# A change to a kernel

A Trainium2 kernel in Tile. Each change is traced through the code before it is run; then its result is given, and at the end why.

## The inputs

From the reference program:

~~~python
D_MODEL = 1024
BATCH = 1
SEQ = 1024
DEPTH = 1
CHUNK = 64
GLA_HEADS = 4
GLA_DK = D_MODEL // 2 // GLA_HEADS
GLA_DV = D_MODEL // GLA_HEADS
GLA_QK = GLA_HEADS * GLA_DK
GLA_V = GLA_HEADS * GLA_DV
GLA_GATE_RANK = 16
GLA_TAU = 16.0
SGU_GROUPS = 4
SGU_BLOCK = 128
SGU_WIDTH = D_MODEL
SGU_DG = SGU_WIDTH // SGU_GROUPS
D_FF = -(-8 * D_MODEL // (3 * 256)) * 256
EPS = 1e-6
IN_SPLITS = (GLA_QK, GLA_QK, GLA_V, GLA_V, GLA_GATE_RANK,
             SGU_WIDTH, SGU_WIDTH, D_MODEL, D_MODEL)
D_IN = int(sum(IN_SPLITS))
IN_OFFSETS = tuple(int(o) for o in np.cumsum(IN_SPLITS)[:-1])
kernel_name = "hybrid_gla_sgu_swiglu_sandwich"
_drawn_inputs = setup_inputs
def setup_inputs(seed: int = 0) -> dict:
    key = jax.random.key(seed)
    ks = jax.random.split(key, 20)
    L = DEPTH
    nrm = jax.random.normal
    def gain(k, shape):
        return 1.0 + 0.05 * nrm(k, shape, jnp.float32)
    return {
        "x": nrm(ks[0], (BATCH, SEQ, D_MODEL), jnp.float32),
        "norm_pre_mix": gain(ks[1], (L, D_MODEL)),
        "w_in": nrm(ks[2], (L, D_MODEL, D_IN), jnp.float32) * D_MODEL ** -0.5,
        "w_gate_up": nrm(ks[3], (L, GLA_GATE_RANK, GLA_QK), jnp.float32) * GLA_GATE_RANK ** -0.5,
        "b_gate": 0.01 * nrm(ks[4], (L, GLA_QK), jnp.float32),
        "gla_norm": gain(ks[5], (L, GLA_HEADS, GLA_DV)),
        "sgu_ln_g": gain(ks[6], (L, SGU_GROUPS, SGU_DG)),
        "sgu_ln_b": 0.02 * nrm(ks[7], (L, SGU_GROUPS, SGU_DG), jnp.float32),
        "w_spatial": nrm(ks[8], (L, SGU_GROUPS, SGU_BLOCK, SGU_BLOCK), jnp.float32) * SGU_BLOCK ** -0.5,
        "b_spatial": 1.0 + 0.02 * nrm(ks[9], (L, SGU_GROUPS, SGU_BLOCK), jnp.float32),
        "w_branch_gla": nrm(ks[10], (L, GLA_V, D_MODEL), jnp.float32) * GLA_V ** -0.5,
        "w_branch_sgu": nrm(ks[11], (L, SGU_WIDTH, D_MODEL), jnp.float32) * SGU_WIDTH ** -0.5,
        "w_out": nrm(ks[12], (L, D_MODEL, D_MODEL), jnp.float32) * D_MODEL ** -0.5,
        "norm_post_mix": gain(ks[13], (L, D_MODEL)),
        "norm_pre_ffn": gain(ks[14], (L, D_MODEL)),
        "w_ffn_in": nrm(ks[15], (L, D_MODEL, 2 * D_FF), jnp.float32) * D_MODEL ** -0.5,
        "w_ffn_out": nrm(ks[16], (L, D_FF, D_MODEL), jnp.float32) * D_FF ** -0.5,
        "norm_post_ffn": gain(ks[17], (L, D_MODEL)),
    }
def setup_inputs(seed=0):
    import zlib
    import numpy as np
    out = dict(_drawn_inputs(seed))
    spreads = {}
    factors = {}
    for name, (base, spread) in spreads.items():
        noise = np.random.default_rng([zlib.crc32(name.encode()), seed]).standard_normal(out[name].shape)
        drawn = base * np.exp(spread * noise) if base else spread * noise
        out[name] = __import__('jax').numpy.asarray(drawn.astype(out[name].dtype))
    for name, factor in factors.items():
        out[name] = (out[name] * factor).astype(out[name].dtype)
    return out
~~~

## The kernel

This version passes the check below.

~~~python
from contextlib import ExitStack
import concourse.bass as bass
import concourse.tile as tile
from concourse import mybir
from concourse.masks import make_identity
from concourse._compat import with_exitstack
F32 = mybir.dt.float32
F32R = mybir.dt.float32r
AF = mybir.ActivationFunctionType
ALU = mybir.AluOpType
PSUM = bass.MemoryType.PSUM
DRAM = bass.MemoryType.DRAM
P = 128
D = 1024
S = 1024
KT = D // P
NT = S // P
HEADS = 4
DK = 128
DV = 256
DFF = 2816
NF = DFF // P
EPS = 1e-6
OQ, OK, OV, OR, OA, OU, OSV, OG1, OG2 = 0, 512, 1024, 2048, 3072, 3088, 4112, 5136, 6160
@with_exitstack
def hybrid_block(ctx, tc, I, out):
    nc = tc.nc
    x = I["x"][0]
    w_in = I["w_in"][0]
    cst = ctx.enter_context(tc.tile_pool(name="cst", bufs=1))
    pa = ctx.enter_context(tc.tile_pool(name="pa", bufs=14))
    pw = ctx.enter_context(tc.tile_pool(name="pw", bufs=4))
    pr = ctx.enter_context(tc.tile_pool(name="pr", bufs=4))
    pl = ctx.enter_context(tc.tile_pool(name="pl", bufs=2))
    px = ctx.enter_context(tc.tile_pool(name="px", bufs=11))
    py = ctx.enter_context(tc.tile_pool(name="py", bufs=2))
    pst = ctx.enter_context(tc.tile_pool(name="pst", bufs=3))
    pm = ctx.enter_context(tc.tile_pool(name="pm", bufs=8))
    ps = ctx.enter_context(tc.tile_pool(name="ps", bufs=4, space=PSUM))
    pt = ctx.enter_context(tc.tile_pool(name="pt", bufs=4, space=PSUM))
    pd = ctx.enter_context(tc.tile_pool(name="pd", bufs=1, space=DRAM))
    def dram(name, shape):
        return pd.tile(shape, F32, tag=name, name=name)
    kd_d = dram("kd_d", [HEADS, P, S])
    u_d = dram("u_d", [KT, P, S])
    o_d = dram("o_d", [KT, P, S])
    g1_d = dram("g1_d", [KT, P, S])
    g2_d = dram("g2_d", [KT, P, S])
    yg_d = dram("yg_d", [KT, P, S])
    ys_d = dram("ys_d", [KT, P, S])
    m_d = dram("m_d", [KT, P, S])
    x1_d = dram("x1_d", [NT, P, D])
    f_d = dram("f_d", [2, NF, P, 512])
    def big(dt, name):
        return pa.tile([P, 4, 512], dt, tag="A", name=name)
    def slot(name, shape=(P, 1024), dt=F32):
        return px.tile(list(shape), dt, tag="X", name=name)
    def load(name, src, shape=(P, 1024)):
        t = pl.tile(list(shape), F32, tag="L", name=name)
        nc.sync.dma_start(out=t, in_=src)
        return t
    def bank(name):
        return ps.tile([P, 512], F32, tag="mm", name=name)
    def tbank(name):
        return pt.tile([P, 512], F32, tag="tp", name=name)
    def small(name, shape):
        return pm.tile(shape, F32, tag="m", name=name)
    def split(hi, lo, src):
        nc.scalar.activation(hi, src, AF.Copy)
        nc.vector.tensor_tensor(out=lo, in0=src, in1=hi, op=ALU.subtract)
    def by4(t):
        return t.rearrange("p (a b) -> p a b", a=4)
    def gain(name):
        return load(f"gain_{name}", I[name][0][None, :].broadcast_to([P, 1024]))
    mhalf = cst.tile([P, 8], F32, name="mhalf")
    nc.gpsimd.memset(mhalf, -0.5)
    ident = cst.tile([P, P], F32, name="ident")
    make_identity(nc, ident)
    def power(rs):
        nc.gpsimd.tensor_tensor(out=rs, in0=rs, in1=mhalf[:, : rs.shape[-1]], op=ALU.pow)
    def rsqrt_mean(ss, n, name):
        rs = small(f"rs_{name}", [P, ss.shape[-1]])
        nc.vector.tensor_scalar(out=rs, in0=ss, scalar1=1.0 / n, scalar2=EPS, op0=ALU.mult, op1=ALU.add)
        power(rs)
        return rs
    def prod3(acc, lh, ll, rh, rl, first, last, onto=False):
        nc.tensor.matmul(acc, lhsT=lh, rhs=rh, start=first, stop=False, skip_group_check=onto)
        nc.tensor.matmul(acc, lhsT=lh, rhs=rl, start=False, stop=False, skip_group_check=onto)
        nc.tensor.matmul(acc, lhsT=ll, rhs=rh, start=False, stop=last, skip_group_check=onto)
    class Background:
        def __init__(self):
            self.tasks = []
        def add(self, gen):
            self.tasks.append(gen)
            return gen
        def step(self, n):
            while n > 0 and self.tasks:
                try:
                    next(self.tasks[0])
                    n -= 1
                except StopIteration:
                    self.tasks.pop(0)
        def need(self, gen):
            while any(t is gen for t in self.tasks):
                self.step(1)
        def drain(self):
            while self.tasks:
                self.step(1)
    bg = Background()
    class Operands:
        def __init__(self, name):
            self.name = name
            self.raw = {}
            self.hl = {}
        def quad(self, r, c):
            if (r, c) not in self.raw:
                self.raw[r, c] = big(F32, f"{self.name}raw{r}{c}")
            return self.raw[r, c]
        def put(self, m, src, cols):
            if m not in self.hl:
                self.hl[m] = (big(F32R, f"{self.name}h{m}"), big(F32R, f"{self.name}l{m}"))
            hi, lo = self.hl[m]
            split(hi[:, :, cols], lo[:, :, cols], src)
        def tile(self, row, tt):
            r = tt // 4
            cols = slice((tt % 4) * P, (tt % 4) * P + P)
            for c in range(2):
                b = tbank(f"tp_{self.name}{tt}{c}")
                for j in range(4):
                    nc.tensor.transpose(b[:, j * P : (j + 1) * P], row[:, (c * 4 + j) * P : (c * 4 + j + 1) * P], ident)
                nc.scalar.activation(self.quad(r, c)[:, :, cols], by4(b), AF.Copy)
        def sum(self, m, x, y, op, cols, eng):
            t = py.tile([P, 4, P], F32, tag="Y", name=f"{self.name}s{m}")
            eng.tensor_tensor(out=t, in0=x[:, :, cols], in1=y[:, :, cols], op=op)
            self.put(m, t, cols)
        def second(self, tt):
            cols = slice((tt % 4) * P, (tt % 4) * P + P)
            self.put(4, self.raw[1, 1][:, :, cols], cols)
            self.sum(2, self.raw[1, 0], self.raw[1, 1], ALU.add, cols, nc.vector)
        def first(self, tt):
            cols = slice((tt % 4) * P, (tt % 4) * P + P)
            self.put(3, self.raw[0, 0][:, :, cols], cols)
        def sum5(self, tt):
            cols = slice((tt % 4) * P, (tt % 4) * P + P)
            self.sum(5, self.raw[0, 0], self.raw[0, 1], ALU.add, cols, nc.vector)
        def sum1(self, tt):
            cols = slice((tt % 4) * P, (tt % 4) * P + P)
            self.sum(1, self.raw[0, 0], self.raw[1, 1], ALU.add, cols, nc.gpsimd)
        def rest(self):
            a11, a12, a21, a22 = self.raw[0, 0], self.raw[0, 1], self.raw[1, 0], self.raw[1, 1]
            s7 = [slot(f"{self.name}s7{i}", (P, 2, 512)) for i in range(2)]
            self.last = nc.gpsimd.tensor_tensor(out=a21, in0=a21, in1=a11, op=ALU.subtract)
            for i in range(2):
                two = slice(2 * i, 2 * i + 2)
                nc.vector.tensor_tensor(out=s7[i], in0=a12[:, two], in1=a22[:, two], op=ALU.subtract)
            hi, lo = big(F32R, f"{self.name}h6"), big(F32R, f"{self.name}l6")
            self.hl[6] = (hi, lo)
            for i in range(2):
                two = slice(2 * i, 2 * i + 2)
                split(hi[:, two], lo[:, two], a21[:, two])
            hi, lo = big(F32R, f"{self.name}h7"), big(F32R, f"{self.name}l7")
            self.hl[7] = (hi, lo)
            for i in range(2):
                two = slice(2 * i, 2 * i + 2)
                split(hi[:, two], lo[:, two], s7[i])
            self.raw = {}
    ORDER = (4, 2, 3, 5, 1, 6, 7)
    class Pair:
        def __init__(self, name, W, c0, c1, done):
            self.name, self.W, self.c0, self.c1, self.done = name, W, c0, c1, done
            self.w = {}
            self.raw = None
            self.park = {}
            self.out = [None, None]
        def fetch(self):
            self.raw = []
            for k in range(2):
                t = pr.tile([P, 4, 256], F32, tag="raw", name=f"raw_{self.name}{k}")
                rows = self.W[k * 512 : (k + 1) * 512, :].rearrange("(k p) c -> p k c", p=P)
                if self.c1 == self.c0 + P:
                    nc.sync.dma_start(out=t, in_=rows[:, :, self.c0 : self.c0 + 256])
                else:
                    nc.sync.dma_start(out=t[:, :, 0:P], in_=rows[:, :, self.c0 : self.c0 + P])
                    nc.sync.dma_start(out=t[:, :, P:256], in_=rows[:, :, self.c1 : self.c1 + P])
                self.raw.append(t)
        def prepare(self, m):
            a, b = self.raw
            w11, w12, w21, w22 = a[:, :, 0:P], a[:, :, P:256], b[:, :, 0:P], b[:, :, P:256]
            ops = {2: (w11,), 5: (w22,), 4: (w21, w11, ALU.subtract), 3: (w12, w22, ALU.subtract),
                   1: (w11, w22, ALU.add), 6: (w11, w12, ALU.add), 7: (w21, w22, ALU.add)}[m]
            src = ops[0]
            if len(ops) == 3:
                src = py.tile([P, 4, P], F32, tag="Y", name=f"wsum_{self.name}{m}")
                nc.vector.tensor_tensor(out=src, in0=ops[0], in1=ops[1], op=ops[2])
            w = pw.tile([P, 2, 4, P], F32R, tag="w", name=f"w_{self.name}{m}")
            split(w[:, 0], w[:, 1], src)
            self.w[m] = w
        def product(self, m, A):
            hi, lo = A.hl[m]
            w = self.w.pop(m)
            base = {6: 3, 7: 1}.get(m)
            acc = self.park[base, "bank"] if base else bank(f"{self.name}_m{m}")
            for k in range(4):
                prod3(acc, w[:, 0, k], w[:, 1, k], hi[:, k], lo[:, k], base is None and k == 0, k == 3, base is not None)
            self.collect(m, acc)
        def collect(self, m, acc):
            pk = self.park
            T1, T2 = slice(0, 512), slice(512, 1024)
            def emit(col, half, in0, in1):
                if self.out[col] is None:
                    self.out[col] = slot(f"{self.name}_o{col}")
                o = self.out[col][:, T2 if half else T1]
                nc.vector.tensor_tensor(out=o, in0=in0, in1=in1, op=ALU.add)
                self.done(self, col, half, o)
            if m == 4:
                pk["a"] = slot(f"{self.name}_pa", (P, 2, 512))
                nc.scalar.activation(pk["a"][:, 0], acc, AF.Copy)
            elif m == 2:
                nc.scalar.activation(pk["a"][:, 1], acc, AF.Copy)
                emit(0, 1, acc, pk["a"][:, 0])
            elif m == 3:
                pk[3, "bank"] = acc
            elif m == 5:
                pk["b"] = slot(f"{self.name}_pb", (P, 2, 512))
                nc.scalar.activation(pk["b"][:, 0], acc, AF.Copy)
                emit(1, 0, pk[3, "bank"], pk["b"][:, 0])
                nc.vector.tensor_tensor(out=pk["a"][:, 0], in0=pk["a"][:, 0], in1=pk["b"][:, 0], op=ALU.subtract)
            elif m == 1:
                pk[1, "bank"] = acc
                nc.scalar.activation(pk["b"][:, 1], acc, AF.Copy)
                nc.vector.tensor_tensor(out=pk["b"][:, 1], in0=pk["b"][:, 1], in1=pk["a"][:, 1], op=ALU.subtract)
            elif m == 6:
                emit(1, 1, acc, pk["b"][:, 1])
            elif m == 7:
                emit(0, 0, acc, pk["a"][:, 0])
                self.park = None
    LEAD = 2
    class Stream:
        def __init__(self, pairs, A, twin):
            self.A = A
            self.todo = []
            self.hold = 11 if twin else 0
            if twin:
                a, b = pairs[:2]
                for g in ((4, 2), (3,), (5,)):
                    self.todo += [(p, m) for p in (a, b) for m in g]
                self.todo += [(p, m) for m in (1, 6, 7) for p in (a, b)]
                pairs = pairs[2:]
            for p in pairs:
                self.todo += [(p, m) for m in ORDER]
            self.order = []
            for p, _ in self.todo:
                if p not in self.order:
                    self.order.append(p)
            self.at = 0
            self.ready = 0
            self.fetched = 0
        def fetch(self, n):
            while self.fetched < min(n, len(self.order)):
                self.order[self.fetched].fetch()
                self.fetched += 1
        def prepare(self, n):
            while self.ready < min(n, len(self.todo)):
                p, m = self.todo[self.ready]
                self.fetch(self.order.index(p) + 1)
                p.prepare(m)
                self.ready += 1
        def run(self, n=None, fill=0):
            end = len(self.todo) if n is None else min(len(self.todo), self.at + n)
            while self.at < end:
                p, m = self.todo[self.at]
                self.prepare(self.at + 1 + LEAD)
                if self.at >= self.hold:
                    self.fetch(self.order.index(p) + 2)
                p.product(m, self.A)
                self.at += 1
                bg.step(fill)
    ones = cst.tile([P, 1], F32, name="ones")
    nc.vector.memset(ones, 1.0)
    zero = cst.tile([P, 1], F32, name="zero")
    nc.vector.memset(zero, 0.0)
    later = cst.tile([P, P], F32, name="later")
    nc.gpsimd.memset(later, 0.0)
    nc.gpsimd.memset(later[0:64, 0:64], 1.0 / 16)
    nc.gpsimd.memset(later[64:128, 64:128], 1.0 / 16)
    nc.gpsimd.affine_select(out=later, in_=later, pattern=[[-1, P]], compare_op=ALU.is_gt, fill=0.0, base=0,
                            channel_multiplier=1)
    laterr = cst.tile([P, P], F32R, name="laterr")
    nc.vector.tensor_copy(laterr, later)
    chunks = cst.tile([P, 2], F32, name="chunks")
    nc.vector.memset(chunks, 0.0)
    nc.vector.memset(chunks[0:64, 0:1], 1.0 / 16)
    nc.vector.memset(chunks[64:128, 1:2], 1.0 / 16)
    chunksr = cst.tile([P, 2], F32R, name="chunksr")
    nc.vector.tensor_copy(chunksr, chunks)
    decay = cst.tile([P, HEADS, NT * 2], F32, name="decay")
    vecs = cst.tile([P, 24], F32, name="vecs")
    ln_g, ln_b, gn = vecs[:, 0:8], vecs[:, 8:16], vecs[:, 16:24]
    A = Operands("a")
    def norm_tile(tt):
        xt = xts[tt]
        a = slot(f"a_{tt}")
        ss = small(f"ss_{tt}", [P, 1])
        nc.scalar.activation(a, xt, AF.Square, accum_out=ss)
        rs = rsqrt_mean(ss, D, f"a{tt}")
        nc.vector.scalar_tensor_tensor(out=a, in0=xt, scalar=rs, in1=g_pre, op0=ALU.mult, op1=ALU.mult)
        A.tile(a, tt)
    def store(dst, t):
        nc.gpsimd.dma_start(out=dst, in_=t)
    def to_dram(func, dst, base):
        def done(p, col, half, o):
            nc.scalar.activation(o, o, func)
            if (col, half) in ((0, 0), (1, 1)):
                store(dst[base + col], p.out[col])
        return done
    heads = [dict() for _ in range(HEADS)]
    groups = [dict() for _ in range(4)]
    def kq_done(h):
        def done(p, col, half, o):
            if col == 1:
                nc.scalar.activation(o, o, AF.Copy, scale=DK ** -0.5)
            if (col, half) == (0, 0):
                heads[h]["k"], heads[h]["q"] = p.out
                heads[h]["kt"] = bg.add(k_rows(h))
        return done
    def v_done(h):
        def done(p, col, half, o):
            if (col, half) == (0, 0):
                heads[h]["vT"] = p.out
                heads[h]["scan"] = bg.add(scan(h))
        return done
    def r_done(h):
        def done(p, col, half, o):
            nc.scalar.activation(o, o, AF.Silu)
            if (col, half) in ((0, 0), (1, 1)):
                bg.need(heads[h]["scan"])
                t = load(f"ot_{h}{col}", o_d[h * 2 + col])
                nc.vector.tensor_tensor(out=t, in0=t, in1=p.out[col], op=ALU.mult)
                store(yg_d[h * 2 + col], t)
        return done
    def sv_done(g):
        def done(p, col, half, o):
            nc.scalar.activation(o, o, AF.Gelu_apprx_tanh)
            if (col, half) == (0, 0):
                groups[g]["vT"] = p.out
                bg.add(spatial(g))
        return done
    def low_rank():
        with tc.issue_after(A.last.ins):
            wa = slot("wa", (P, KT, 16))
            nc.gpsimd.dma_start(out=wa, in_=w_in[:, OA : OA + 16].rearrange("(k p) c -> p k c", p=P))
            wah = slot("wah", (P, KT, 64), F32R)
            nc.gpsimd.tensor_copy(wah, zero.broadcast_to([P, KT * 64]).rearrange("p (k c) -> p k c", k=KT))
            al = slot("al", (96, S))
            nc.gpsimd.memset(al[64:96, :], 1.0)
            wg = slot("wg", (96, 512))
            nc.gpsimd.memset(wg, 0.0)
            nc.gpsimd.dma_start(out=wg[0:16, :], in_=I["w_gate_up"][0])
            nc.gpsimd.dma_start(out=wg[32:48, :], in_=I["w_gate_up"][0])
            nc.gpsimd.dma_start(out=wg[64:65, :], in_=I["b_gate"][0:1, :])
            vr = slot("vr", (24, P))
            nc.gpsimd.dma_start(out=vr[0:8], in_=I["sgu_ln_g"][0].rearrange("g (c p) -> (g c) p", p=P))
            nc.gpsimd.dma_start(out=vr[8:16], in_=I["sgu_ln_b"][0].rearrange("g (c p) -> (g c) p", p=P))
            nc.gpsimd.dma_start(out=vr[16:24], in_=I["gla_norm"][0].rearrange("g (c p) -> (g c) p", p=P))
        split(wah[:, :, 0:16], wah[:, :, 32:48], wa)
        b = tbank("vecT")
        nc.tensor.transpose(b[:, 0:24], vr, ident[0:24, 0:24])
        nc.vector.tensor_copy(vecs, b[:, 0:24])
        for half in range(2):
            acc = bank(f"al_{half}")
            terms = ((3, 0), (7, 1), (4, 1)) if half == 0 else ((6, 0), (3, 0), (4, 1))
            n = 0
            for m, c in terms:
                hi, lo = A.hl[m]
                for k in range(4):
                    for part in (hi, lo):
                        nc.tensor.matmul(acc[0:64], lhsT=wah[:, c * 4 + k, :], rhs=part[:, k], start=n == 0,
                                         stop=n == 23)
                        n += 1
            nc.scalar.activation(al[0:64, half * 512 : half * 512 + 512], acc[0:64], AF.Copy)
        return al, wg
    def decays(al, wg):
        lh = slot("lh", (P, 1024), F32R)
        ll = slot("ll", (P, 1024), F32R)
        e = slot("e")
        for h in range(HEADS):
            lgs = []
            for q in range(2):
                lg = tbank(f"lg_{h}{q}")
                lgs.append(lg)
                for j in range(4):
                    tt = q * 4 + j
                    nc.tensor.matmul(lg[:, j * P : (j + 1) * P], lhsT=al[:, tt * P : (tt + 1) * P],
                                     rhs=wg[:, h * P : (h + 1) * P], start=True, stop=True)
                nc.scalar.activation(e[:, q * 512 : q * 512 + 512], lg, AF.Abs)
            yield
            yield
            nc.scalar.activation(e, e, AF.Exp, scale=-1.0)
            nc.scalar.activation(e, e, AF.Ln, bias=ones)
            for q in range(2):
                cols = slice(q * 512, q * 512 + 512)
                nc.vector.scalar_tensor_tensor(out=e[:, cols], in0=lgs[q], scalar=0.0, in1=e[:, cols], op0=ALU.min,
                                               op1=ALU.subtract)
            split(lh, ll, e)
            for _ in range(6):
                yield
            tot = tbank(f"tot_{h}")
            for tt in range(NT):
                for part, first in ((lh, True), (ll, False)):
                    nc.tensor.matmul(tot[:, 2 * tt : 2 * tt + 2], lhsT=part[:, tt * P : (tt + 1) * P], rhs=chunksr,
                                     start=first, stop=not first)
            nc.scalar.activation(decay[:, h], tot[:, 0 : NT * 2], AF.Exp)
            yield
            yield
            kd = slot(f"kd_{h}")
            for q in range(2):
                cols = slice(q * 512, q * 512 + 512)
                gg = tbank(f"gg_{h}{q}")
                nc.tensor.matmul(gg, lhsT=laterr, rhs=lh[:, cols], start=True, stop=False)
                nc.tensor.matmul(gg, lhsT=laterr, rhs=ll[:, cols], start=False, stop=True)
                nc.scalar.activation(kd[:, cols], gg, AF.Exp)
            store(kd_d[h], kd)
            yield
    def k_rows(h):
        bg.need(heads[0]["decays"])
        kd = load(f"kdl_{h}", kd_d[h])
        kk = slot(f"kk_{h}")
        for q in range(2):
            b = tbank(f"kt_{h}{q}")
            for j in range(4):
                tt = q * 4 + j
                nc.tensor.transpose(b[:, j * P : (j + 1) * P], heads[h]["k"][:, tt * P : (tt + 1) * P], ident)
            cols = slice(q * 512, q * 512 + 512)
            nc.vector.tensor_tensor(out=kk[:, cols], in0=b, in1=kd[:, cols], op=ALU.mult)
            yield
        heads[h]["kk"] = kk
    def scan(h):
        hd = heads[h]
        v = [None, None]
        state = None
        o = None
        def rows(half):
            v[half] = slot(f"v_{h}{half}", (P, 4, DV))
            for q in range(2):
                b = tbank(f"vt_{h}{half}{q}")
                for j in range(2):
                    tt = half * 4 + q * 2 + j
                    for c in range(2):
                        nc.tensor.transpose(b[:, (j * 2 + c) * P : (j * 2 + c + 1) * P],
                                            hd["vT"][c][:, tt * P : (tt + 1) * P], ident)
                nc.scalar.activation(v[half][:, q * 2 : q * 2 + 2, :], b.rearrange("p (a b) -> p a b", a=2), AF.Copy)
                yield
        def update(tt):
            ubs = [tbank(f"u_{h}{tt}{c}") for c in range(2)]
            for j in range(2):
                for c in range(2):
                    part = slice(c * 64, c * 64 + 64)
                    nc.tensor.matmul(ubs[c][:, j * DV : (j + 1) * DV],
                                     lhsT=hd["kk"][part, (tt + j) * P : (tt + j + 1) * P],
                                     rhs=v[(tt + j) // 4][part, (tt + j) % 4, :], start=True, stop=True)
            return ubs
        for half in range(2):
            yield from rows(half)
        on = None
        for tt in range(NT):
            if tt % 2 == 0:
                ubs = update(tt)
                yield
            sts = []
            for c in range(2):
                st = pst.tile([P, DV], F32, tag="st", name=f"st_{h}{tt}{c}")
                u = ubs[c][:, (tt % 2) * DV : (tt % 2) * DV + DV]
                if state is None:
                    nc.vector.tensor_copy(st, u)
                else:
                    i = tt * 2 + c
                    nc.vector.scalar_tensor_tensor(out=st, in0=state, scalar=decay[:, h, i : i + 1], in1=u,
                                                   op0=ALU.mult, op1=ALU.add)
                state = st
                sts.append(st)
            yield
            if tt % 2 == 0:
                o = tbank(f"o_{h}{tt}")
            oc = slice((tt % 2) * DV, (tt % 2) * DV + DV)
            for c in range(2):
                t0 = tt * P + c * 64
                nc.tensor.matmul(o[c * 64 : c * 64 + 64, oc], lhsT=hd["q"][:, t0 : t0 + 64], rhs=sts[c], start=True,
                                 stop=True)
            yield
            if tt % 4 == 0:
                on = slot(f"on_{h}{tt}", (P, 4, DV))
            if tt % 2 == 1:
                ss = small(f"sso_{h}{tt}", [P, 2])
                for j in range(2):
                    nc.scalar.activation(on[:, tt % 4 - 1 + j, :], o[:, j * DV : (j + 1) * DV], AF.Square,
                                         accum_out=ss[:, j : j + 1])
                rs = rsqrt_mean(ss, DV, f"o{h}{tt}")
                for j in range(2):
                    nc.vector.tensor_scalar(out=on[:, tt % 4 - 1 + j, :], in0=o[:, j * DV : (j + 1) * DV],
                                            scalar1=rs[:, j : j + 1], scalar2=None, op0=ALU.mult)
                yield
                yield
            if tt % 4 == 3:
                half = tt // 4
                oT = slot(f"oT_{h}{half}", (P, 2, 512))
                for c in range(2):
                    b = tbank(f"ot_{h}{half}{c}")
                    for j in range(4):
                        nc.tensor.transpose(b[:, j * P : (j + 1) * P], on[:, j, c * P : (c + 1) * P], ident)
                    nc.scalar.activation(oT[:, c], b, AF.Copy, scale=gn[:, h * 2 + c : h * 2 + c + 1])
                    yield
                store(o_d[h * 2 : h * 2 + 2, :, half * 512 : half * 512 + 512].rearrange("k p t -> p k t"), oT)
    def mixer_constants():
        wsp = slot("wsp", (P, 4, P))
        nc.sync.dma_start(out=wsp, in_=I["w_spatial"][0].rearrange("g i j -> i g j"))
        for _ in range(4):
            yield
        wT = cst.tile([P, 4, P], F32, name="wT")
        groups[0]["wT"] = wT
        b = tbank("wspT")
        for g in range(4):
            nc.tensor.transpose(b[:, g * P : (g + 1) * P], wsp[:, g], ident)
        nc.vector.tensor_copy(wT, by4(b))
        nc.vector.memset(wT[64:128, :, 0:64], 0.0)
        yield
        allone = slot("allone", (P, P))
        nc.vector.memset(allone, 1.0)
        rb = tbank("rowsum")
        nc.tensor.matmul(rb, lhsT=allone, rhs=wT.rearrange("p a b -> p (a b)"), start=True, stop=True)
        bsp = slot("bsp", (P, 4, P))
        nc.sync.dma_start(out=bsp, in_=I["b_spatial"][0:1].broadcast_to([P, 4, P]))
        bias = slot("bias", (P, 8, P))
        groups[0]["bias"] = bias
        for ct in range(8):
            g = ct // 2
            nc.vector.scalar_tensor_tensor(out=bias[:, ct], in0=rb[:, g * P : (g + 1) * P],
                                           scalar=ln_b[:, ct : ct + 1], in1=bsp[:, g], op0=ALU.mult, op1=ALU.add)
        yield
    def spatial(g):
        vT = groups[g]["vT"]
        wT, bias = groups[0]["wT"], groups[0]["bias"]
        vns = []
        for half in range(2):
            vn = slot(f"vn_{g}{half}", (P, 4, DV))
            for q in range(2):
                b = tbank(f"st_{g}{half}{q}")
                for j in range(2):
                    tt = half * 4 + q * 2 + j
                    for c in range(2):
                        nc.tensor.transpose(b[:, (j * 2 + c) * P : (j * 2 + c + 1) * P],
                                            vT[c][:, tt * P : (tt + 1) * P], ident)
                mv = small(f"mv_{g}{half}{q}", [P, 2, 2])
                bs = small(f"bs_{g}{half}{q}", [P, 2, 6])
                for j in range(2):
                    nc.vector.bn_stats(out=bs[:, j], in_=b[:, j * DV : (j + 1) * DV])
                    nc.vector.bn_aggr(out=mv[:, j], in_=bs[:, j])
                rs = small(f"rsv_{g}{half}{q}", [P, 2])
                nc.vector.tensor_scalar(out=rs, in0=mv[:, :, 1], scalar1=EPS, scalar2=None, op0=ALU.add)
                power(rs)
                for j in range(2):
                    nc.vector.tensor_scalar(out=vn[:, q * 2 + j], in0=b[:, j * DV : (j + 1) * DV],
                                            scalar1=mv[:, j, 0:1], scalar2=rs[:, j : j + 1], op0=ALU.subtract,
                                            op1=ALU.mult)
                yield
            vns.append(vn)
        for half in range(2):
            vn = vns[half]
            ut = load(f"ut_{g}{half}", u_d[g * 2 : g * 2 + 2, :, half * 512 : half * 512 + 512].rearrange("k p t -> p k t"),
                      (P, 2, 512))
            y = slot(f"ys_{g}{half}", (P, 2, 512))
            for c in range(2):
                ct = g * 2 + c
                mb = tbank(f"mx_{g}{half}{c}")
                for j in range(4):
                    nc.tensor.matmul(mb[:, j * P : (j + 1) * P], lhsT=vn[:, j, c * P : (c + 1) * P], rhs=wT[:, g],
                                     start=True, stop=True)
                nc.vector.scalar_tensor_tensor(out=by4(y[:, c]), in0=by4(mb), scalar=ln_g[:, ct : ct + 1],
                                               in1=bias[:, ct : ct + 1, :].broadcast_to([P, 4, P]), op0=ALU.mult,
                                               op1=ALU.add)
                yield
            nc.vector.tensor_tensor(out=y, in0=y, in1=ut, op=ALU.mult)
            store(ys_d[g * 2 : g * 2 + 2, :, half * 512 : half * 512 + 512].rearrange("k p t -> p k t"), y)
    def pair(kind, i):
        off, dst, func = {"su": (OU, u_d, AF.Gelu_apprx_tanh), "g1": (OG1, g1_d, AF.Sigmoid),
                          "g2": (OG2, g2_d, AF.Sigmoid), "v": (OV, None, None), "r": (OR, None, None),
                          "sv": (OSV, None, None), "kq": (OK, None, None)}[kind]
        done = {"kq": kq_done, "v": v_done, "r": r_done, "sv": sv_done}
        d = done[kind](i) if kind in done else to_dram(func, dst, i * 2)
        if kind == "kq":
            return Pair(f"kq{i}", w_in, OK + i * P, OQ + i * P, d)
        return Pair(f"{kind}{i}", w_in, off + i * 256, off + i * 256 + P, d)
    plan = [("su", 0), ("su", 1), ("kq", 0), ("v", 0), ("kq", 1), ("v", 1), ("su", 2), ("kq", 2), ("v", 2), ("su", 3),
            ("kq", 3), ("v", 3), ("g1", 0), ("r", 0), ("sv", 0), ("g1", 1), ("r", 1), ("sv", 1), ("g1", 2), ("r", 2),
            ("sv", 2), ("g1", 3), ("r", 3), ("sv", 3), ("g2", 0), ("g2", 1), ("g2", 2), ("g2", 3)]
    stream = Stream([pair(k, i) for k, i in plan], A, True)
    xts = {}
    with tc.manual_schedule(engines={mybir.EngineType.SP}):
        g_row = slot("g_row", (1, D))
        nc.sync.dma_start(out=g_row, in_=I["norm_pre_mix"][0:1, :])
        for q in (2, 3, 0, 1):
            xx = pa.tile([P, 2, D], F32, tag="A", name=f"xx_{q}")
            for i in range(2):
                tt = q * 2 + i
                nc.sync.dma_start(out=xx[:, i], in_=x[tt * P : (tt + 1) * P, :])
                xts[tt] = xx[:, i]
                if tt == 7:
                    stream.fetch(1)
                if tt == 1:
                    stream.fetch(2)
    one_row = slot("one_row", (1, P))
    nc.vector.memset(one_row, 1.0)
    g_pre = slot("g_pre")
    for j in range(2):
        b = tbank(f"gb_{j}")
        nc.tensor.matmul(b, lhsT=one_row, rhs=g_row[:, j * 512 : j * 512 + 512], start=True, stop=True)
        nc.scalar.activation(g_pre[:, j * 512 : j * 512 + 512], b, AF.Copy)
    for tt in (4, 5, 6, 7, 0, 1, 2, 3):
        norm_tile(tt)
        if tt > 3:
            A.second(tt)
        else:
            A.first(tt)
        if tt == 7:
            stream.prepare(2)
        if tt == 1:
            stream.prepare(4)
            stream.run(1)
    stream.run(3)
    stream.prepare(6)
    stream.run(2)
    for tt in (0, 1, 2, 3):
        A.sum5(tt)
    stream.run(1)
    for tt in (0, 1, 2, 3):
        A.sum1(tt)
    stream.run(1)
    A.rest()
    stream.run(6)
    heads[0]["decays"] = bg.add(decays(*low_rank()))
    stream.run(70, 2)
    bg.add(mixer_constants())
    stream.run(None, 2)
    bg.drain()
    def weights(W, c0, tag):
        ws = []
        for i in range(2):
            raw = pr.tile([P, 4, 256], F32, tag="raw", name=f"raw_{tag}{i}")
            nc.sync.dma_start(out=raw, in_=W[i * 512 : (i + 1) * 512, c0 : c0 + 256].rearrange("(k p) c -> p k c", p=P))
            for j in range(2):
                w = pw.tile([P, 2, 2, 256], F32R, tag="w", name=f"w_{tag}{i}{j}")
                split(w[:, 0], w[:, 1], raw[:, 2 * j : 2 * j + 2])
                ws.append(w)
        return ws
    def col_tile(A, ws, c, half, name):
        acc = bank(name)
        cols = slice(c * P, c * P + P)
        for kt in range(KT):
            hi, lo = A[kt // 4][half]
            w = ws[kt // 2]
            prod3(acc, w[:, 0, kt % 2, cols], w[:, 1, kt % 2, cols], hi[:, kt % 4, :], lo[:, kt % 4, :],
                  kt == 0, kt == KT - 1)
        return acc
    def load_quads(src, name, halves):
        A = [[None, None], [None, None]]
        for half in halves:
            for q in range(2):
                hi, lo = big(F32R, f"{name}h{q}{half}"), big(F32R, f"{name}l{q}{half}")
                A[q][half] = (hi, lo)
                for i in range(2):
                    k0 = q * 4 + i * 2
                    t = load(f"{name}r{q}{half}{i}",
                             src[k0 : k0 + 2, :, half * 512 : half * 512 + 512].rearrange("k p t -> p k t"), (P, 2, 512))
                    split(hi[:, i * 2 : i * 2 + 2], lo[:, i * 2 : i * 2 + 2], t)
        return A
    ysT = load_quads(ys_d, "ys", (0, 1))
    wb = I["w_branch_sgu"][0]
    for j in range(4):
        w = weights(wb, j * 256, f"bs{j}")
        for c in range(2):
            ct = j * 2 + c
            gt = slot(f"g2t_{ct}")
            nc.sync.dma_start(out=gt, in_=g2_d[ct])
            for half in range(2):
                acc = col_tile(ysT, w, c, half, f"bs_{ct}{half}")
                cols = slice(half * 512, half * 512 + 512)
                nc.vector.tensor_tensor(out=gt[:, cols], in0=acc, in1=gt[:, cols], op=ALU.mult)
            store(m_d[ct], gt)
    ygT = load_quads(yg_d, "yg", (1, 0))
    wb = I["w_branch_gla"][0]
    mT = [[None, None], [None, None]]
    for j in range(4):
        w = weights(wb, j * 256, f"bg{j}")
        for half in (1, 0):
            if j % 2 == 0:
                mT[j // 2][half] = (big(F32R, f"mh{j}{half}"), big(F32R, f"ml{j}{half}"))
            hi, lo = mT[j // 2][half]
            for c in range(2):
                ct = j * 2 + c
                acc = col_tile(ygT, w, c, half, f"bg_{ct}{half}")
                gt = slot(f"g1t_{ct}{half}", (P, 2, 512))
                cols = slice(half * 512, half * 512 + 512)
                nc.sync.dma_start(out=gt[:, 0], in_=g1_d[ct, :, cols])
                nc.sync.dma_start(out=gt[:, 1], in_=m_d[ct, :, cols])
                m = py.tile([P, 512], F32, tag="Y", name=f"m_{ct}{half}")
                nc.vector.tensor_tensor(out=m, in0=acc, in1=gt[:, 0], op=ALU.mult)
                nc.vector.tensor_tensor(out=m, in0=m, in1=gt[:, 1], op=ALU.add)
                split(hi[:, ct % 4], lo[:, ct % 4], m)
    def wide_weights(W, rows, j, tag, pools):
        ws = []
        for i in range(0, len(rows), 2):
            raw = pr.tile([P, 2, 512], F32, tag="raw", name=f"raw_{tag}{i}")
            r0 = rows[i] * P
            nc.sync.dma_start(out=raw, in_=W[r0 : r0 + 2 * P, j * 512 : (j + 1) * 512].rearrange("(k p) c -> p k c", p=P))
            for k in range(2):
                pool, tg = pools(rows[i + k])
                w = pool.tile([P, 2, 512], F32R, tag=tg, name=f"w_{tag}{i + k}")
                split(w[:, 0], w[:, 1], raw[:, k])
                ws.append(w)
        return ws
    def scaled_half(mix, ss, acc, j, g):
        cols = slice(j * 512, j * 512 + 512)
        junk = py.tile([P, 512], F32, tag="Y", name="junk")
        nc.scalar.activation(junk, acc, AF.Square, accum_out=ss[:, j : j + 1])
        nc.vector.tensor_tensor(out=mix[:, cols], in0=acc, in1=g[:, cols], op=ALU.mult)
    def both(ss, name):
        nc.vector.tensor_tensor(out=ss[:, 2:3], in0=ss[:, 0:1], in1=ss[:, 1:2], op=ALU.add)
        return rsqrt_mean(ss[:, 2:3], D, name)
    def gain_slot(name):
        t = slot(f"gain_{name}")
        nc.sync.dma_start(out=t, in_=I[name][0:1, :].broadcast_to([P, D]))
        return t
    g_pm = gain_slot("norm_post_mix")
    g_pf = gain_slot("norm_pre_ffn")
    Hs = Operands("h")
    wf = I["w_ffn_in"][0]
    fpend = {}
    def f_done(i):
        def done(p, col, half, o):
            if col == 0:
                nc.scalar.activation(o, o, AF.Silu)
            if half in fpend.setdefault(i, {}):
                a, b = p.out[0], p.out[1]
                cols = slice(half * 512, half * 512 + 512)
                nc.vector.tensor_tensor(out=a[:, cols], in0=a[:, cols], in1=b[:, cols], op=ALU.mult)
                store(f_d[half, i], a[:, cols])
            fpend[i][half] = True
        return done
    fstream = Stream([Pair(f"f{i}", wf, i * P, DFF + i * P, f_done(i)) for i in range(NF)], Hs, True)
    mixes = {}
    wo = I["w_out"][0]
    late = []
    for half, j, fin in ((1, 0, False), (1, 1, True), (0, 1, False), (0, 0, True)):
        w = wide_weights(wo, list(range(KT)), j, f"wo{half}{j}", lambda k: (pw, "w") if k < 4 else (px, "X"))
        for tt in range(half * 4, half * 4 + 4):
            acc = bank(f"wo_{tt}{j}")
            c = slice((tt % 4) * P, (tt % 4) * P + P)
            for kt in range(KT):
                hi, lo = mT[kt // 4][half]
                prod3(acc, hi[:, kt % 4, c], lo[:, kt % 4, c], w[kt][:, 0], w[kt][:, 1], kt == 0, kt == KT - 1)
                if kt == 3 and len(late) >= (2 if fin else 1):
                    late.pop(0)()
            if not fin:
                mixes[tt] = (slot(f"mix_{tt}"), small(f"ssm_{tt}", [P, 4]))
            if tt == 3 and fin:
                fstream.prepare(2)
            mix, ss = mixes[tt]
            scaled_half(mix, ss, acc, j, g_pm)
            if fin:
                xt = load(f"xr_{tt}", x[tt * P : (tt + 1) * P, :])
                rs = both(ss, f"pm{tt}")
                nc.vector.scalar_tensor_tensor(out=xt, in0=mix, scalar=rs, in1=xt, op0=ALU.mult, op1=ALU.add)
                store(x1_d[tt], xt)
                nc.scalar.activation(mix, xt, AF.Square, accum_out=ss[:, 3:4])
                rs = rsqrt_mean(ss[:, 3:4], D, f"pf{tt}")
                nc.vector.scalar_tensor_tensor(out=mix, in0=xt, scalar=rs, in1=g_pf, op0=ALU.mult, op1=ALU.mult)
                def after(mix=mix, tt=tt):
                    Hs.tile(mix, tt)
                    if tt > 3:
                        Hs.second(tt)
                    else:
                        Hs.first(tt)
                late.append(after)
    fstream.run(1)
    late.pop(0)()
    fstream.run(2)
    late.pop(0)()
    fstream.prepare(6)
    for tt in range(4):
        Hs.sum5(tt)
    fstream.run(2)
    for tt in range(4):
        Hs.sum1(tt)
    fstream.run(1)
    Hs.rest()
    fstream.run()
    g_po = gain_slot("norm_post_ffn")
    w2 = I["w_ffn_out"][0]
    HOLD = 4
    mixes = {}
    def load_f(half):
        fT = []
        for f0 in range(0, NF, 4):
            n = min(4, NF - f0)
            hi, lo = big(F32R, f"fh{half}{f0}"), big(F32R, f"fl{half}{f0}")
            for i in range(0, n, 2):
                t = load(f"fr{half}{f0}{i}", f_d[half, f0 + i : f0 + i + 2].rearrange("k p t -> p k t"), (P, 2, 512))
                split(hi[:, i : i + 2], lo[:, i : i + 2], t)
            fT.append((hi, lo))
        return fT
    fT = load_f(1)
    for half, j, fin in ((1, 0, False), (1, 1, True), (0, 1, False), (0, 0, True)):
        w = []
        accs = [bank(f"fo_{half}{j}{t}") for t in range(4)]
        def fmul(f, t):
            hi, lo = fT[f // 4]
            prod3(accs[t], hi[:, f % 4, t * P : (t + 1) * P], lo[:, f % 4, t * P : (t + 1) * P], w[f][:, 0],
                  w[f][:, 1], f == 0, f == NF - 1)
        last = half == 0 and fin
        cut = NF - HOLD if last else NF - 2
        for f in range(0, NF, 2):
            w += wide_weights(w2, [f, f + 1], j, f"w2{half}{j}{f}", lambda k: (px, "X") if last and k >= cut else (pw, "w"))
            if f < cut:
                for ff in (f, f + 1):
                    for t in range(4):
                        fmul(ff, t)
        now = fT
        if fin and half == 1:
            nxt = load_f(0)
        for t in range(4):
            tt = half * 4 + t
            fT = now
            for f in range(cut, NF):
                fmul(f, t)
            if not fin:
                mixes[tt] = (slot(f"y_{tt}"), small(f"ssy_{tt}", [P, 3]))
            mix, ss = mixes[tt]
            scaled_half(mix, ss, accs[t], j, g_po)
            if fin:
                if half == 1 or t > 1:
                    xt = slot(f"x1_{tt}")
                    nc.sync.dma_start(out=xt, in_=x1_d[tt])
                else:
                    xt = load(f"x1_{tt}", x1_d[tt])
                rs = both(ss, f"po{tt}")
                for q in (1, 0):
                    cols = slice(q * 512, q * 512 + 512)
                    nc.vector.scalar_tensor_tensor(out=xt[:, cols], in0=mix[:, cols], scalar=rs, in1=xt[:, cols],
                                                   op0=ALU.mult, op1=ALU.add)
                    if last:
                        nc.sync.dma_start(out=out[0, tt * P : (tt + 1) * P, cols], in_=xt[:, cols])
                if not last:
                    store(out[0, tt * P : (tt + 1) * P, :], xt)
        if fin and half == 1:
            fT = nxt
_INS = ["x", "norm_pre_mix", "w_in", "w_gate_up", "b_gate", "gla_norm", "sgu_ln_g", "sgu_ln_b", "w_spatial",
        "b_spatial", "w_branch_gla", "w_branch_sgu", "w_out", "norm_post_mix", "norm_pre_ffn", "w_ffn_in",
        "w_ffn_out", "norm_post_ffn"]
def kernel(**inputs):
    import numpy as np
    import concourse.bacc as bacc
    from concourse.bass_utils import run_bass_kernel_spmd as run
    nc = bacc.Bacc("TRN2", target_bir_lowering=False, num_devices=1)
    arrays, I = {}, {}
    for n in _INS:
        a = np.ascontiguousarray(inputs[n])
        arrays[f"in_{n}"] = a
        I[n] = nc.dram_tensor(f"in_{n}", a.shape, mybir.dt.from_np(a.dtype), kind="ExternalInput").ap()
    out = nc.dram_tensor("out_0", (1, S, D), F32, kind="ExternalOutput").ap()
    with tile.TileContext(nc, schedule_with_timeline_sim=True) as tc:
        hybrid_block(tc, I, out)
    r = run(nc, [arrays], core_ids=[0])
    return r.results[0]["out_0"]
~~~

## The check

Each version is built for the chip and then run in the instruction-level simulator with its race detector on. The run must end, and the outputs must be finite and agree with the reference within bounds. A version can fail by a data race, a semaphore race, a deadlock, NaN or inf, wrong values, a read of memory that it has not written, or a refusal by the build. The simulator fills memory that was never written with NaN and refuses most reads of bytes that still belong to an earlier tile. Tile gives a tile its slot at its first write; tiles of one tag take their slots in the order in which the code first writes them, while other ready work may be reordered; a deadlock over slots is found when the kernel is built.

## Change 1, to the kernel above

~~~diff
--- before.py
+++ after.py
@@ -279,7 +279,7 @@
     nc.vector.memset(ones, 1.0)
     zero = cst.tile([P, 1], F32, name="zero")
     nc.vector.memset(zero, 0.0)
-    later = cst.tile([P, P], F32, name="later")
+    later = slot("later", (P, P))
     nc.gpsimd.memset(later, 0.0)
     nc.gpsimd.memset(later[0:64, 0:64], 1.0 / 16)
     nc.gpsimd.memset(later[64:128, 64:128], 1.0 / 16)
@@ -287,12 +287,13 @@
                             channel_multiplier=1)
     laterr = cst.tile([P, P], F32R, name="laterr")
     nc.vector.tensor_copy(laterr, later)
-    chunks = cst.tile([P, 2], F32, name="chunks")
-    nc.vector.memset(chunks, 0.0)
-    nc.vector.memset(chunks[0:64, 0:1], 1.0 / 16)
-    nc.vector.memset(chunks[64:128, 1:2], 1.0 / 16)
-    chunksr = cst.tile([P, 2], F32R, name="chunksr")
-    nc.vector.tensor_copy(chunksr, chunks)
+    ind = slot("ind", (P, NT, 16))
+    nc.gpsimd.memset(ind, 0.0)
+    for tt in range(NT):
+        nc.gpsimd.memset(ind[0:64, tt, 2 * tt : 2 * tt + 1], 1.0 / 16)
+        nc.gpsimd.memset(ind[64:128, tt, 2 * tt + 1 : 2 * tt + 2], 1.0 / 16)
+    indr = cst.tile([P, NT, 16], F32R, name="indr")
+    nc.gpsimd.tensor_copy(indr, ind)
     decay = cst.tile([P, HEADS, NT * 2], F32, name="decay")
     vecs = cst.tile([P, 24], F32, name="vecs")
     ln_g, ln_b, gn = vecs[:, 0:8], vecs[:, 8:16], vecs[:, 16:24]
@@ -407,10 +408,14 @@
             tot = tbank(f"tot_{h}")
             for tt in range(NT):
                 for part, first in ((lh, True), (ll, False)):
-                    nc.tensor.matmul(tot[:, 2 * tt : 2 * tt + 2], lhsT=part[:, tt * P : (tt + 1) * P], rhs=chunksr,
-                                     start=first, stop=not first)
-            nc.scalar.activation(decay[:, h], tot[:, 0 : NT * 2], AF.Exp)
-            yield
+                    nc.tensor.matmul(tot[0:16, 0:P], lhsT=indr[:, tt], rhs=part[:, tt * P : (tt + 1) * P],
+                                     start=first and tt == 0, stop=not first and tt == NT - 1)
+            dec = py.tile([16, P], F32, tag="Y", name=f"dec_{h}")
+            nc.scalar.activation(dec, tot[0:16, 0:P], AF.Exp)
+            yield
+            yield
+            nc.tensor.transpose(tot[:, 256:272], dec, ident[0:16, 0:16])
+            nc.vector.tensor_copy(decay[:, h], tot[:, 256:272])
             yield
             kd = slot(f"kd_{h}")
             for q in range(2):
@@ -424,23 +429,26 @@
     def k_rows(h):
         bg.need(heads[0]["decays"])
         kd = load(f"kdl_{h}", kd_d[h])
-        kk = slot(f"kk_{h}")
         for q in range(2):
             b = tbank(f"kt_{h}{q}")
             for j in range(4):
                 tt = q * 4 + j
                 nc.tensor.transpose(b[:, j * P : (j + 1) * P], heads[h]["k"][:, tt * P : (tt + 1) * P], ident)
             cols = slice(q * 512, q * 512 + 512)
-            nc.vector.tensor_tensor(out=kk[:, cols], in0=b, in1=kd[:, cols], op=ALU.mult)
-            yield
-        heads[h]["kk"] = kk
+            nc.vector.tensor_tensor(out=kd[:, cols], in0=b, in1=kd[:, cols], op=ALU.mult)
+            yield
+        kh, kl = slot(f"kh_{h}", (P, 1024), F32R), slot(f"kl_{h}", (P, 1024), F32R)
+        split(kh, kl, kd)
+        heads[h]["kk"] = (kh, kl)
+        yield
     def scan(h):
         hd = heads[h]
         v = [None, None]
         state = None
         o = None
         def rows(half):
-            v[half] = slot(f"v_{h}{half}", (P, 4, DV))
+            vh, vl = slot(f"vh_{h}{half}", (P, 4, DV), F32R), slot(f"vl_{h}{half}", (P, 4, DV), F32R)
+            v[half] = (vh, vl)
             for q in range(2):
                 b = tbank(f"vt_{h}{half}{q}")
                 for j in range(2):
@@ -448,21 +456,23 @@
                     for c in range(2):
                         nc.tensor.transpose(b[:, (j * 2 + c) * P : (j * 2 + c + 1) * P],
                                             hd["vT"][c][:, tt * P : (tt + 1) * P], ident)
-                nc.scalar.activation(v[half][:, q * 2 : q * 2 + 2, :], b.rearrange("p (a b) -> p a b", a=2), AF.Copy)
+                two = slice(q * 2, q * 2 + 2)
+                split(vh[:, two], vl[:, two], b.rearrange("p (a b) -> p a b", a=2))
                 yield
         def update(tt):
             ubs = [tbank(f"u_{h}{tt}{c}") for c in range(2)]
             for j in range(2):
                 for c in range(2):
                     part = slice(c * 64, c * 64 + 64)
-                    nc.tensor.matmul(ubs[c][:, j * DV : (j + 1) * DV],
-                                     lhsT=hd["kk"][part, (tt + j) * P : (tt + j + 1) * P],
-                                     rhs=v[(tt + j) // 4][part, (tt + j) % 4, :], start=True, stop=True)
+                    kh, kl = (k[part, (tt + j) * P : (tt + j + 1) * P] for k in hd["kk"])
+                    vh, vl = (t[part, (tt + j) % 4, :] for t in v[tt // 4])
+                    prod3(ubs[c][:, j * DV : (j + 1) * DV], kh, kl, vh, vl, True, True)
             return ubs
-        for half in range(2):
-            yield from rows(half)
+        yield from rows(0)
         on = None
         for tt in range(NT):
+            if tt == 2:
+                yield from rows(1)
             if tt % 2 == 0:
                 ubs = update(tt)
                 yield
@@ -589,9 +599,12 @@
         if kind == "kq":
             return Pair(f"kq{i}", w_in, OK + i * P, OQ + i * P, d)
         return Pair(f"{kind}{i}", w_in, off + i * 256, off + i * 256 + P, d)
-    plan = [("su", 0), ("su", 1), ("kq", 0), ("v", 0), ("kq", 1), ("v", 1), ("su", 2), ("kq", 2), ("v", 2), ("su", 3),
-            ("kq", 3), ("v", 3), ("g1", 0), ("r", 0), ("sv", 0), ("g1", 1), ("r", 1), ("sv", 1), ("g1", 2), ("r", 2),
-            ("sv", 2), ("g1", 3), ("r", 3), ("sv", 3), ("g2", 0), ("g2", 1), ("g2", 2), ("g2", 3)]
+    plan = [("su", i) for i in range(4)]
+    for i in range(4):
+        plan += [("kq", i), ("v", i), ("g1", i)]
+    for i in range(4):
+        plan += [("sv", i), ("r", i)] + ([("g2", i)] if i < 2 else [])
+    plan += [("g2", 2), ("g2", 3)]
     stream = Stream([pair(k, i) for k, i in plan], A, True)
     xts = {}
     with tc.manual_schedule(engines={mybir.EngineType.SP}):
@@ -637,7 +650,7 @@
     A.rest()
     stream.run(6)
     heads[0]["decays"] = bg.add(decays(*low_rank()))
-    stream.run(70, 2)
+    stream.run(98, 2)
     bg.add(mixer_constants())
     stream.run(None, 2)
     bg.drain()
~~~

### Trace

1. The diff, hunk by hunk.
 - `later` moves from `cst` to `slot` (tag X, 11 buffers of 4 KiB). `chunks` and `chunksr` go. `ind` (tag X, [P, 8, 16]) and `indr` (cst, F32R, 512 bytes) come.
 - `decays`: `tot` becomes one accumulation of 16 matmuls into `tot[0:16, 0:P]`, then Exp into `dec` (tag Y, 2 buffers), then a transpose into `tot[:, 256:272]` and a copy to `decay`.
 - `k_rows`: product in place in `kd` (tag L), then a split into `kh`, `kl` (two X slots), plus one more yield.
 - `rows`: two F32R X slots per half, filled by `split` from PSUM.
 - `update`: `prod3` on K=64 slices.
 - `scan`: `rows(1)` moves to `tt == 2`.
 - `plan` is reordered, and `run(70, 2)` becomes `run(98, 2)`.

2. Early slots. `later` is fully written by `memset(later, 0.0)` before `affine_select` and the copy to `laterr`. `ind` is fully zeroed, then column 2tt on partitions 0-63 and 2tt+1 on 64-127 are set. For tt=7 these are columns 14 and 15, inside 16. `indr` gets F32R from a gpsimd `tensor_copy`, the form also used for `wah`. Both X tiles die at those copies, and neither depends on a later X tile. `cst` adds 512 bytes and loses the 512 of `later` plus the two small tiles, so space does not grow.

3. Does `tot` hold the same numbers? `lg` has tokens on partitions and DK on columns, so `lh` tile tt is [token, dk]. With `lhsT=indr[:, tt]` (128 x 16) and rhs 128 x 128 the output is 16 x 128. Row 2tt collects chunk 0 of tile tt, row 2tt+1 chunk 1, and every other row gets 0 times a finite number. start is set only at tt=0 with `lh`, stop only at tt=7 with `ll`. That is one group, opened once, and nothing else touches the bank meanwhile.

4. Transpose into the same bank. By the Trainium skill's PSUM page, a write with the first-matmul flag clears written bits over the whole bank in the quadrants it writes, not data. `tot[0:16, 0:P]` has already been read by the Exp, since `dec` is the transpose's input, so nothing still accumulates. `dec` is [16, 128] and identity is `ident[0:16, 0:16]`, giving [128, 16]. Column 2tt+c matches `i = tt * 2 + c` in `scan`. Exp before the transpose gives the same values.

5. Can `dec` lock tag Y? Between its write and its read there are two yields, so a foreground `wsum` may want its slot. Releasing `dec` needs only the transpose, which needs `dec`, `ident` and the bank already held. None of those waits for a later Y tile. The suspicion closes there.

6. `k_rows`. `kd` is loaded, each half is multiplied in place at identical addresses, and both halves precede `split(kh, kl, kd)`. `heads[h]["kk"]` is set in the third call. `step` only advances `tasks[0]`, and `kq_done` adds `k_rows(h)` before `v_done` adds `scan(h)`, so `kk` exists. In the new plan kq0 is the fifth pair; `decays` is registered after 14 products, before it.

7. `rows` and `update`. `split` reads PSUM once per instruction: the ACT copy, then a DVE subtract with b in PSUM and hi in SBUF. Tile orders ACT and DVE on the bank. Shapes are [P, 2, 256] on all sides. `v[tt // 4]` for even tt and j in 0..1 equals the old `(tt + j) // 4`. For tt=0 and tt=2 the half is 0; for tt=4 it is 1, written at tt=2. The generator expressions are unpacked at once.

8. Accumulation in the u banks. For j=0, c=0 the three matmuls finish before another group begins in `ubs[0]`; j=1 opens later in the same bank, clearing bits of a finished group only. Row tiles 0-63 and 64-127 write `ubs[0]` and `ubs[1]`, different banks, so the skill's hazard of two row tiles in one bank is absent. Are F32R operands with K=64 starting at partition 64 legal? The skill allows row positions at 0/32/64/96 and states no exclusion for float32r; this stays a small residual risk, as does M=16 with F32R, though `acc[0:64]` already uses a partial width.

9. X slots during `decays` (12 yields per head, 48 in all, 2 per product). su2 takes steps 0-14, su3 14-28, kq0 28-42. Live at worst: al, wg, lh, ll, e, kd plus the pair's pa, o0, pb, o1 = 10. By step 38 al, wg and e have their last readers. This is lighter than the old order, which held kq0 and v0 outputs here.

10. X slots in scan(0). Calls 1-2 follow v0's m7, then two follow each g1 product. Order of first writes: vh0, vl0, pa, o0, on_0, pb, o1, vh1, vl1. When `pb` is written the live tiles are q, kh, kl, vT x2, vh0, vl0, on_0, pa, o0, pb = 11. Then `o1` needs a twelfth. Can anything be released without a later X tile? vT's last readers are the transposes of `rows(1)`, which need only tp banks. Banks in order are u x2, o_0, vt10, vt11; the u banks free through `st`, and o_0 through the norm into on_0, already allocated. So vT's two slots free, and `o1` fits.

11. Next vh1 and vl1. Live before them: q, kh, kl, vh0, vl0, on_0 and g1's four = 10. vh1 makes 11. For vl1, g1's m1, m6, m7 can finish; they write only allocated tiles and the m3 and m1 banks. That releases four slots. No cycle closes, since vt10 and vt11 sit in tp banks while g1 uses mm banks.

12. Middle and end of a scan. With kq1 beside it: q, kh, kl, vh1, vl1, on_0, pa, o0, oT, pb, o1 = 11, and on_0 and oT free by themselves. With v1: q, kh, kl, vh1, vl1, on_4, k1, q1, pa, o0, oT = 11; scan(0) then finishes with no further X tile, before v1's pb is needed. The scan takes 36 steps and k_rows 3, against 42 per three pairs, so no backlog builds from head to head.

13. The last head. 14 + 98 = 112 products is 16 pairs, ending at g1_3. `mixer_constants` is added there, and sv0 ends at 119, so `spatial(0)` queues behind it and finds wT and bias. At r0: vT x2, scan(3)'s six, pa, o0, oT = 11; scan(3) then completes by itself before `wsp`. Later: bias, vT x2, two vn, ys and a pair's four = 10.

14. Order through DRAM. All four su pairs precede any sv, so `u_d` is stored before `spatial` loads it. `r_done` calls `bg.need(heads[h]["scan"])`, and the key exists for every h since v3 precedes r0; `o_d` is therefore written earlier in code, and Tile tracks the DRAM tile.

15. Weighing. No fault was found. The riskiest new access is `o1` of g1 as a twelfth X tile in scan; the line that closes it is `hd["vT"][c][:, tt * P : (tt + 1) * P]` in `rows(1)`, vT's last read, needing no X slot. What remains is a possible slot cycle missed in hand counting, or a rule on F32R with K=64. The forecast is that the version builds, ends and agrees.

Verdict before the run: it passes the check (chance of passing: 82 in 100).

### Result

The version passed the check.

## Why change 1 passed

A near version deadlocked:

~~~text
DeadlockException: Deadlock detected!
Tile on_00_1625 (needed by I-1653, InstActivation from kernel.py::505) is waiting for a slot of tag 'X' of pool 'px' (bufs=11); all of that tag's slots are held by kh_0_1524, kl_0_1525, kq0_o1_889, kq1_o0_1227, kq1_o1_1286, su2_o0_1649, su2_pa_1623, v1_o0_1416, v1_o1_1487, vh_00_1528, vl_00_1529.
Tile u_021_1719 (needed by I-1723, InstMatmult from kernel.py::87) is waiting for a slot of tag 'tp' of pool 'pt' (bufs=4); all of that tag's slots are held by o_00_1596, u_020_1718, vt_010_1680, vt_011_1687.
[cut]
~~~

From that version to this one:

~~~diff
--- before.py
+++ after.py
@@ -600,7 +600,10 @@
             return Pair(f"kq{i}", w_in, OK + i * P, OQ + i * P, d)
         return Pair(f"{kind}{i}", w_in, off + i * 256, off + i * 256 + P, d)
-    plan = [("su", 0), ("su", 1), ("kq", 0), ("v", 0), ("kq", 1), ("v", 1), ("su", 2), ("kq", 2), ("v", 2), ("su", 3),
-            ("kq", 3), ("v", 3), ("g1", 0), ("r", 0), ("sv", 0), ("g1", 1), ("r", 1), ("sv", 1), ("g1", 2), ("r", 2),
-            ("sv", 2), ("g1", 3), ("r", 3), ("sv", 3), ("g2", 0), ("g2", 1), ("g2", 2), ("g2", 3)]
+    plan = [("su", i) for i in range(4)]
+    for i in range(4):
+        plan += [("kq", i), ("v", i), ("g1", i)]
+    for i in range(4):
+        plan += [("sv", i), ("r", i)] + ([("g2", i)] if i < 2 else [])
+    plan += [("g2", 2), ("g2", 3)]
     stream = Stream([pair(k, i) for k, i in plan], A, True)
     xts = {}
@@ -648,5 +651,5 @@
     stream.run(6)
     heads[0]["decays"] = bg.add(decays(*low_rank()))
-    stream.run(70, 2)
+    stream.run(98, 2)
     bg.add(mixer_constants())
     stream.run(None, 2)
~~~

The place the message names is `px`, 11 slots of tag X, when `scan(0)` first writes `on`. `decays` has 48 yields and runs at two per product from product 14, so it ends near product 38. `k_rows(0)` and `scan(0)` wait behind it.

With the old plan kq1 and v1 are already multiplied when `on_00` is first written, near product 44. The message lists exactly that. Scan(0) holds five slots: `kq0_o1`, `kh_0`, `kl_0`, `vh_00`, `vl_00`. Four more wait for head 1's tasks queued behind it: `kq1_o0`, `kq1_o1`, `v1_o0`, `v1_o1`. su2 holds `su2_pa` and `su2_o0`. That makes 11, and `on_00` is a twelfth. Head 1 cannot release anything before scan(0) advances. That su2 needs its later X tiles behind `on_00` is likely; the message is cut.

`plan = [("su", i) for i in range(4)]` spends the first 28 of the 48 decay steps on su2 and su3, which are stored at once, and `("kq", i), ("v", i), ("g1", i)` puts one storable pair beside each scan. At `on_00` no head 1 tile exists: five scan tiles, at most two of v0, g1's `pa` and `o0`, and `on_00` make 10. The rule, first writes of one tag in code order over 11 buffers, comes from the stated check; the message shows it at work.

The trace in hindsight. The forecast was right. Steps 9 to 12 decided it: 12 yields per head, 48 in all; the first-write order around `on_0`; 36 scan steps plus 3 against 42 per three pairs. All recount correctly. Step 9 saw that the old order held kq0 and v0 outputs during `decays`, though not that head 1's four outputs would fill the pool. The near message supports step 10: `vt_010` and `vt_011` had banks and no v0 output held a slot. The pass settles step 8's doubt over F32R with K=64 and M=16 for build and simulator only; the chip was not run.

To carry over. When a change adds tiles to a shared tag and background tasks run one at a time, count at each first write the outputs parked for tasks still queued together with the other live tiles, and check that the order of foreground work keeps that sum within the buffers, or that a slot can be released without a later tile of that tag.
